# A change to a kernel

A Trainium2 kernel in raw Bass. Each change is traced through the code before it is run; then its result is given, and at the end why.

## The inputs

From the reference program:

~~~python
D_MODEL = 1024
BATCH = 1
SEQ = 1024
DEPTH = 1
D_MIX = D_MODEL
D_REC = D_MIX // 2
N_REC_BLOCKS = 8
REC_BLOCK = D_REC // N_REC_BLOCKS
CONV_WIDTH = 4
RGLRU_C = 8.0
D_ATT = D_MIX - D_REC
HEAD_DIM = 64
N_HEADS = D_ATT // HEAD_DIM
Q_BLOCK = 128
D_IN_PROJ = 2 * D_REC + 3 * D_ATT + N_HEADS
N_EXPERTS = 32
TOP_K = 4
D_EXPERT = D_MODEL
SWIGLU_LIMIT = 7.0
SWIGLU_ALPHA = 1.702
EXPERT_BLOCK = 128
EPS = 1e-6
kernel_name = "hybrid_rglru_fox_moe_layer"
_drawn_inputs = setup_inputs
def setup_inputs(seed: int = 0) -> dict:
    key = jax.random.key(seed)
    ks = jax.random.split(key, 24)
    f32 = jnp.float32
    L = DEPTH
    def nrm(k, shape, scale):
        return jax.random.normal(k, shape, f32) * scale
    a0 = jax.random.uniform(ks[9], (L, D_REC), f32, 0.9, 0.999)
    sig = a0 ** (1.0 / RGLRU_C)
    rg_lambda = jnp.log(sig) - jnp.log1p(-sig)
    return {
        "x": nrm(ks[0], (BATCH, SEQ, D_MODEL), 1.0),
        "ln1_w": 1.0 + nrm(ks[1], (L, D_MODEL), 0.02),
        "w_in": nrm(ks[2], (L, D_MODEL, D_IN_PROJ), D_MODEL ** -0.5),
        "conv_w": nrm(ks[3], (L, CONV_WIDTH, D_REC), CONV_WIDTH ** -0.5),
        "conv_b": nrm(ks[4], (L, D_REC), 0.02),
        "w_rg_a": nrm(ks[5], (L, N_REC_BLOCKS, REC_BLOCK, REC_BLOCK), REC_BLOCK ** -0.5),
        "b_rg_a": nrm(ks[6], (L, D_REC), 0.02),
        "w_rg_i": nrm(ks[7], (L, N_REC_BLOCKS, REC_BLOCK, REC_BLOCK), REC_BLOCK ** -0.5),
        "b_rg_i": nrm(ks[8], (L, D_REC), 0.02),
        "rg_lambda": rg_lambda,
        "b_forget": jax.random.uniform(ks[10], (L, N_HEADS), f32, 1.0, 4.0),
        "q_norm_w": 1.0 + nrm(ks[11], (L, HEAD_DIM), 0.02),
        "k_norm_w": 1.0 + nrm(ks[12], (L, HEAD_DIM), 0.02),
        "rec_out_norm_w": 1.0 + nrm(ks[13], (L, D_REC), 0.02),
        "attn_out_norm_w": 1.0 + nrm(ks[14], (L, D_ATT), 0.02),
        "w_out": nrm(ks[15], (L, D_MIX, D_MODEL), D_MIX ** -0.5),
        "ln2_w": 1.0 + nrm(ks[16], (L, D_MODEL), 0.02),
        "w_router": nrm(ks[17], (L, D_MODEL, N_EXPERTS), D_MODEL ** -0.5),
        "b_router": nrm(ks[18], (L, N_EXPERTS), 0.01),
        "w_gate_up": nrm(ks[19], (L, N_EXPERTS, D_MODEL, 2 * D_EXPERT), D_MODEL ** -0.5),
        "b_gate_up": nrm(ks[20], (L, N_EXPERTS, 2 * D_EXPERT), 0.02),
        "w_down": nrm(ks[21], (L, N_EXPERTS, D_EXPERT, D_MODEL), D_EXPERT ** -0.5),
        "b_down": nrm(ks[22], (L, N_EXPERTS, D_MODEL), 0.02),
    }
def setup_inputs(seed=0):
    import zlib
    import numpy as np
    out = dict(_drawn_inputs(seed))
    spreads = {}
    factors = {'b_rg_a': 4.714,
     'b_rg_i': 4.983,
     'q_norm_w': 2.759,
     'k_norm_w': 2.759,
     'b_gate_up': 6.825,
     'b_down': 7.832}
    for name, (base, spread) in spreads.items():
        noise = np.random.default_rng([zlib.crc32(name.encode()), seed]).standard_normal(out[name].shape)
        drawn = base * np.exp(spread * noise) if base else spread * noise
        out[name] = __import__('jax').numpy.asarray(drawn.astype(out[name].dtype))
    for name, factor in factors.items():
        out[name] = (out[name] * factor).astype(out[name].dtype)
    return out
~~~

## The kernel

This version passes the check below. Parts that the changes do not touch are left out, as marked.

~~~python
from contextlib import ExitStack
import concourse.bass as bass
from concourse import mybir
P = 128
D = 1024
S = 1024
T = S // P
KT = D // P
DR = 512
CT = DR // P
H, HD = 8, 64
TAPS = 4
E_, TOPK = 32, 4
CHUNK = 256
NB = CHUNK // P
WIDTHS = (256, 192, 176, 160, 144, 128, 112, 96)
NV = len(WIDTHS)
ITEMS = E_ + TOPK * S // CHUNK
# ... lines 19 to 24 left out
AX = mybir.AxisListType
KIB = 1024
# ... lines 27 to 30 left out
        self.eng, self.sem, self.n = eng, sem, 0
# ... lines 32 to 35 left out
def stage_a(nc, m, a):
    with ExitStack() as ctx:
        def at(name, shape, dt, off):
            return nc.alloc_sbuf_tensor_at("A_" + name, shape, dt, offset=m.base + off)
        def sem(name):
            m.done_sems.append(nc.alloc_semaphore(name="A_" + name))
            return m.done_sems[-1]
        def psum(name, shape):
            return ctx.enter_context(nc.psum_tensor("A_" + name, shape, F32))
# ... lines 45 to 48 left out
        w_st = [at(f"w_st{i}", [P, KT, P], F32, o + 4 * KIB * i) for i in range(3)]
        w_hi = [at(f"w_hi{i}", [P, KT, P], F32R, o + 4 * KIB * (3 + i)) for i in range(2)]
        w_lo = [at(f"w_lo{i}", [P, KT, P], F32R, o + 4 * KIB * (5 + i)) for i in range(2)]
# ... lines 52 to 93 left out
        w_in_s = [sem(f"w_in{i}") for i in range(3)]
# ... lines 95 to 128 left out
        def _(pool):
            for row, src in ((0, a.ln1_w[0]), (8, a.conv_w[0].rearrange("t c -> (t c)")), (24, a.conv_b[0]),
# ... lines 131 to 133 left out
                pool.dma_start(prm_rows[row:row + n, :], src.rearrange("(k p) -> k p", p=P)).then_inc(prm_in, 16)
            for row, src in ((40, a.q_norm_w), (41, a.k_norm_w)):
                for half in range(2):
                    pool.dma_start(prm_rows[row:row + 1, half * HD:(half + 1) * HD], src).then_inc(prm_in, 16)
# ... lines 138 to 163 left out
        def _(act):
            step = Chain(act, act_step)
            def split_hi(n):
                act.wait_ge(w_in_s[n % 3], 16 * (n // 3 + 1))
                if n < 16:
                    if n >= 2:
                        act.wait_ge(proj_s, n - 1)
                    act.activation(w_hi[n % 2][:], w_st[n % 3][:], ACT.Copy).then_inc(whi_s, 1)
                else:
                    if n == 16:
                        act.wait_ge(rec_s, CT)
                    act.activation(v_hi[:, :, (n - 16) * P:(n - 15) * P], w_st[n % 3][:], ACT.Copy).then_inc(whi_s, 1)
# ... lines 176 to 186 left out
            for g in range(2 * KT):
                k, half = g // 2, g % 2
                act.wait_ge(turned, g + 1)
                act.activation(h_hi[:, k, half * 512:(half + 1) * 512], p_in[g % 2][:, 0, :], ACT.Copy,
                               scale=ln1[:, k:k + 1]).then_inc(h_hi_s, 1)
            act.wait_ge(lam_abs, 1)
            act.activation(zexp[:, 0:CT], zabs[:, 0:CT], ACT.Exp, scale=-1.0).then_inc(lam_exp, 1)
            act.wait_ge(lam_one, 1)
            act.activation(zlog[:, 0:CT], zone[:, 0:CT], ACT.Ln).then_inc(lam_log, 1)
            act.activation(wf_hi[:], wf_st[:], ACT.Copy).then_inc(fhi_s, 1)
            for n in range(16):
# ... lines 198 to 201 left out
                if n < 8 and n % 2 == 0:
# ... lines 203 to 205 left out
                    act.activation(u_pad[:, TAPS - 1:TAPS - 1 + S], pin, ACT.Copy).then_inc(u_s, 1)
                elif n < 8:
# ... lines 208 to 218 left out
                    act.activation(rgate[:], rgate[:], ACT.Tanh, scale=decay_pos[:, c:c + 1]).then_inc(tanh_s, 1)
                    act.wait_ge(var_s, c + 1)
                    act.activation(denom[:], denom[:], ACT.Sqrt).then_inc(sqrt_s, 1)
                else:
# ... lines 223 to 227 left out
                    act.activation(m.qk[:, j, :], pin, ACT.Copy).then_inc(qk_s, 1)
# ... lines 229 to 235 left out
            for t in range(T):
                act.wait_ge(v_mm, t + 1)
                act.activation(m.v[:, t, :], p_in[(t // 2) % 2][:, t % 2, :], ACT.Copy).then_inc(v_act, 1)
            act.wait_ge(lam_abs, 2)
            act.activation(zexp, zabs, ACT.Exp, scale=-1.0).then_inc(lam_exp, 1)
# ... lines 241 to 243 left out
        def _(dve):
            step = Chain(dve, dve_step)
            def split_lo(n):
# ... lines 247 to 249 left out
                dve.tensor_tensor(lo, w_st[n % 3][:], f32(hi), ALU.subtract).then_inc(wlo_s, 1)
            def log1p_exp(w, turn):
                e, one, diff, mask, log = (q[:, 0:w] for q in (zexp, zone, zdiff, zmask, zlog))
                dve.wait_ge(lam_exp, turn)
                dve.tensor_scalar(one, e, 1.0, None, ALU.add).then_inc(lam_one, 1)
# ... lines 255 to 300 left out
            for n in range(16):
                split_lo(n + 2)
                c = n // 2
                if n < 8 and n % 2 == 0:
                    dve.wait_ge(u_s, c + 1)
                    for tap in range(TAPS):
                        src = u_pad[:, tap:tap + S]
# ... lines 308 to 348 left out
        def _(pe):
# ... lines 350 to 356 left out
            pe.transpose(p_g[1][:, 1, 0:50], prm_rows[0:50, :], m.ident[0:50, 0:50]).then_inc(prm_mm, 1)
# ... lines 358 to 428 left out
def stage_b(nc, m, a):
    with ExitStack() as ctx:
        def at(name, shape, dt, off):
            return nc.alloc_sbuf_tensor_at("B_" + name, shape, dt, offset=m.base + off)
        def sem(name):
            return ctx.enter_context(nc.semaphore("B_" + name))
# ... lines 435 to 516 left out
        def _(act):
            for n in range(NS):
# ... lines 519 to 523 left out
                if n % 2 == 0:
# ... lines 525 to 527 left out
                    act.activation(probs_t[n % 2][:, 0:L], p_t[:, 0:L], ACT.Copy).then_inc(turn_act, 1)
                if n in WO_AT:
                    k = WO_AT[n]
                    act.wait_ge(wo_in, 16 * (k + 1))
                    act.activation(m.wo_hi[:, k, :], wo_st[:], ACT.Copy).then_inc(wo_hi_s, 1)
        @block.vector
        def _(dve):
# ... lines 535 to 537 left out
            for g in range(2 * H):
# ... lines 539 to 542 left out
                dve.tensor_tensor_scan(out=c_key[:, h, half * 512:(half + 1) * 512], data0=ones[:],
                                       data1=p_s[g % 2][:, 0:512],
                                       initial=(c_key[:, h, 511:512] if half else 0.0),
                                       op0=ALU.mult, op1=ALU.add).then_inc(cs_s, 1)
            def subtract(n):
# ... lines 548 to 552 left out
                dve.tensor_tensor_reduce(out=scores[n % 3][:, 0:L], in0=p_s[n % 2][:, 0:L], in1=c_key[:, h, 0:L],
                                         scale=1.0, scalar=-3.0e38, op0=ALU.subtract, op1=ALU.max,
# ... lines 555 to 582 left out
def stage_c(nc, m, a):
    with ExitStack() as ctx:
        def at(name, shape, dt, off):
            return nc.alloc_sbuf_tensor_at("C_" + name, shape, dt, offset=m.base + off)
        def sem(name):
            return ctx.enter_context(nc.semaphore("C_" + name))
# ... lines 589 to 616 left out
        def _(sp):
            sp.dma_start(ln2_row[:], a.ln2_w[0:1, :].to_broadcast([P, D])).then_inc(in_s, 16)
            sp.dma_start(w_router[:], a.w_router[0].rearrange("(k p) n -> p k n", p=P)).then_inc(in_s, 16)
            sp.dma_start(br_row[:], a.b_router[0:1, :].to_broadcast([P, E_])).then_inc(in_s, 16)
# ... lines 621 to 635 left out
        def _(act):
# ... lines 637 to 648 left out
            for g in range(CT):
                act.wait_ge(rec_n, g + 1)
                act.activation(mix_hi[:, g, :], m.rec[:, g, :], ACT.Copy).then_inc(mix_hi_s, 1)
            for g in range(2 * CT):
                c, half = g % CT, g // CT
                act.wait_ge(turned, g + 1)
                act.activation(mix_hi[:, CT + c, half * 512:(half + 1) * 512], p_m[g % 2][:], ACT.Copy,
                               scale=att_w[:, c:c + 1]).then_inc(mix_hi_s, 1)
            for t in range(T):
# ... lines 658 to 670 left out
                act.activation(h2t[t % 2][:, 0:4, :].rearrange("p k n -> p (k n)"), p_m[0][:], ACT.Copy).then_inc(h2t_s, 1)
                act.activation(h2t[t % 2][:, 4:8, :].rearrange("p k n -> p (k n)"), p_m[1][:], ACT.Copy).then_inc(h2t_s, 1)
        @block.vector
        def _(dve):
# ... lines 675 to 700 left out
            def logits(t):
                dve.wait_ge(log_mm, t + 1)
                dve.tensor_tensor(m.logits[:, t, :], p_l[:], br_row[:], ALU.add).then_inc(log_s, 1)
            for t in range(T):
# ... lines 705 to 708 left out
                dve.tensor_tensor(x2[t % 2][:], p_o[t % 2][:], x_res[t % 2][:], ALU.add).then_inc(x2_s, 1)
# ... lines 710 to 719 left out
        def _(pe):
# ... lines 721 to 750 left out
            def turn(t):
# ... lines 752 to 756 left out
                for k in range(KT):
                    ins = pe.transpose(p_m[k // 4][:, (k % 4) * P:(k % 4 + 1) * P], h2[t % 2][:, k * P:(k + 1) * P],
                                       m.ident[:])
# ... lines 760 to 778 left out
def stage_d(nc, m, a):
    NI = ITEMS + 1
    SLOTB = NB * NI
# ... lines 782 to 788 stand in the diff
                n *= s_
            off = place[0]
            place[0] += -(-n // 64) * 64
            assert place[0] <= 186 * KIB
            return nc.alloc_sbuf_tensor_at("D_" + name, shape, dt, offset=m.base + off)
        def sem(name):
            return ctx.enter_context(nc.semaphore("D_" + name))
        top8, idx8 = at("top8", [P, T, 8], F32), at("idx8", [P, T, 8], U32)
        idx_f, ex, esum = at("idx_f", [P, TK], F32), at("ex", [P, T, TOPK], F32), at("esum", [P, T], F32)
        iota_e, iota_lo, iota_hi = at("iota_e", [P, E_], F32), at("iota_lo", [P, P], F32), at("iota_hi", [P, SLOTB], F32)
        row_no = at("row_no", [P, TK], F32)
        picked = at("picked", [P, TK, E_], F32)
        chosen, chosen_b = at("chosen", [P, T, E_], F32), at("chosen_b", [P, T, E_], BF16)
        tri, ones_b = at("tri", [P, P], BF16), at("ones_b", [P, P], BF16)
        cnt, full, rem, part = (at(n, [P, E_], F32) for n in ("cnt", "full", "rem", "part"))
        base_full, jump, full_rows = (at(n, [P, E_], F32) for n in ("base_full", "jump", "full_rows"))
        limit = at("limit", [P, NV + 1], F32)
        over = at("over", [P, NV + 1, E_], F32)
        kind, share, upto, start = (at(n, [P, NV, E_], F32) for n in ("kind", "share", "upto", "start"))
        ones_f = at("ones_f", [P, NV * E_], F32)
        item_no, eid, eid_i = at("item_no", [P, 1], F32), at("eid", [P, 1], F32), at("eid_i", [P, 1], I32)
        past_full = at("past_full", [P, T, E_], F32)
        place_in, slot_of = at("place_in", [P, T, E_], F32), at("slot_of", [P, TK, E_], F32)
# ... lines 812 to 815 left out
        bgu_rows, bd_rows = at("bgu_rows", [E_, 2 * D], F32), at("bd_rows", [E_, D], F32)
        p_pos = ctx.enter_context(nc.psum_tensor("D_p_pos", [P, T, E_], F32))
        p_cnt = ctx.enter_context(nc.psum_tensor("D_p_cnt", [P, E_], F32))
        p_tab = ctx.enter_context(nc.psum_tensor("D_p_tab", [P, 2, SLOTB], F32))
        p_b = ctx.enter_context(nc.psum_tensor("D_p_b", [P, 32, E_], F32))
        p_eid = ctx.enter_context(nc.psum_tensor("D_p_eid", [P, P], F32))
        dve_step, pool_step = sem("dve_step"), sem("pool_step")
# ... lines 823 to 834 stand in the diff
            for ap, pattern, base, mult in ((iota_e, [[1, E_]], 0, 0), (iota_lo, [[1, P]], 0, 0),
                                            (iota_hi, [[1, SLOTB]], 0, 0), (row_no, [[P, T], [S, TOPK]], 1, 1),
                                            (item_no, [[0, 1]], 0, 1), (limit, [[-16, NV + 1]], WIDTHS[1] + 16, 0)):
                step(pool.iota(ap[:], pattern=pattern, base=base, channel_multiplier=mult,
                               allow_small_or_imprecise_dtypes=True))
            step(pool.memset(ones_b[:], 1.0))
            step(pool.affine_select(out=tri[:], in_=ones_b[:], compare_op=ALU.is_gt, fill=0.0, base=0,
                                    pattern=[[1, P]], channel_multiplier=-1))
            step(pool.memset(limit[:, NV:NV + 1], 0.0))
# ... lines 844 to 846 left out
        def _(act):
# ... lines 848 to 850 left out
            act.activation(m.bias[:], p_b[:, 0:24, :].rearrange("p j e -> p e j"), ACT.Copy).then_inc(bias_s, 1)
        @block.vector
        def _(dve):
# ... lines 854 to 861 left out
            step(dve.tensor_tensor(picked[:], iota_e[:].unsqueeze(1).to_broadcast([P, TK, E_]),
                                   idx_f[:].unsqueeze(2).to_broadcast([P, TK, E_]), ALU.is_equal))
            step(dve.tensor_reduce(chosen[:], picked[:].rearrange("p (t k) e -> p t e k", k=TOPK), AX.X, ALU.add))
            dve.tensor_copy(chosen_b[:], chosen[:]).then_inc(chosen_s, 1)
            dve.wait_ge(ex_s, 1)
            step(dve.tensor_reduce(esum[:], ex[:], AX.X, ALU.add))
# ... lines 868 to 872 left out
            for q in range(2, S // CHUNK + 1):
                step(dve.tensor_scalar(part[:], cnt[:], float(q * CHUNK), None, ALU.is_ge))
                step(dve.tensor_tensor(full[:], full[:], part[:], ALU.add))
            step(dve.tensor_scalar(full_rows[:], full[:], float(CHUNK), None, ALU.mult))
            step(dve.tensor_tensor(rem[:], cnt[:], full_rows[:], ALU.subtract))
            step(dve.tensor_tensor(over[:], rem[:].unsqueeze(1).to_broadcast([P, NV + 1, E_]),
                                   limit[:].unsqueeze(2).to_broadcast([P, NV + 1, E_]), ALU.is_gt))
            step(dve.tensor_tensor(kind[:], over[:, 1:NV + 1, :], over[:, 0:NV, :], ALU.subtract))
            step(dve.tensor_copy(share[:], kind[:]))
            step(dve.tensor_tensor(share[:, 0, :], share[:, 0, :], full[:], ALU.add))
# ... lines 883 to 888 stand in the diff
            step(dve.tensor_tensor(start[:], start[:], kind[:], ALU.mult))
            step(dve.tensor_reduce(jump[:], start[:].rearrange("p v e -> p e v"), AX.X, ALU.add))
# ... lines 891 to 896 stand in the diff
            step(dve.tensor_tensor(place_in[:], place_in[:], past_full[:], ALU.add))
            step(dve.tensor_tensor(slot_of[:].rearrange("p (t k) e -> p t k e", k=TOPK),
                                   picked[:].rearrange("p (t k) e -> p t k e", k=TOPK),
                                   place_in[:].unsqueeze(2).to_broadcast([P, T, TOPK, E_]), ALU.mult))
            step(dve.tensor_reduce(dest[:], slot_of[:], AX.X, ALU.add))
            step(dve.tensor_copy(dest_i[:], dest[:]))
            step(dve.tensor_scalar(lo_i[:], dest_i[:], P - 1, None, ALU.bitwise_and))
# ... lines 904 to 907 left out
            for q in range(TK):
                dve.tensor_scalar(one_lo[:, q, :], iota_lo[:], lo_f[:, q:q + 1], None, ALU.is_equal)
                dve.tensor_scalar(val_hi[:, q, 0, :], iota_hi[:], hi_f[:, q:q + 1], row_no[:, q:q + 1],
# ... lines 911 to 925 stand in the diff
            step(dve.tensor_scalar(far[:], raw[:], 0.0, float(FAR), ALU.is_equal, ALU.mult))
            step(dve.scalar_tensor_tensor(out=ids_f[:], in0=raw[:], scalar=-1.0, in1=far[:], op0=ALU.add, op1=ALU.add))
            step(dve.tensor_copy(m.rows_out[:], ids_f[:]))
            step(dve.tensor_copy(ids_i[:], ids_f[:]))
            step(dve.tensor_scalar(ids_i[:], ids_i[:], S - 1, None, ALU.bitwise_and))
            step(dve.tensor_copy(ids_f[:], ids_i[:]))
            step(dve.tensor_tensor(ids_f[:], ids_f[:], far[:], ALU.add))
            step(dve.tensor_copy(m.rows_in[:], ids_f[:]))
        @block.tensor
        def _(pe):
            pe.wait_ge(bias_in, 32)
            for j in range(24):
                src = bgu_rows[:, j * P:(j + 1) * P] if j < 16 else bd_rows[:, (j - 16) * P:(j - 15) * P]
                ins = pe.transpose(p_b[:, j, :], src, m.ident[0:E_, 0:E_])
# ... lines 940 to 942 left out
            for t in range(T):
                ins = pe.matmul(p_pos[:, t, :], tri[:], chosen_b[:, t, :], start=True, stop=t == 0)
                for s_ in range(t):
                    ins = pe.matmul(p_pos[:, t, :], ones_b[:], chosen_b[:, s_, :], start=False, stop=s_ == t - 1)
            ins.then_inc(pos_mm, 1)
# ... lines 948 to 960 stand in the diff
    LOW = 2.0 ** -2
    LN_LOW, LN_HIGH = 2.0 ** -6, 100.0
    tag = "E" if fast else "G"
    NC = 12
    NG = 8
    CW = 256
# ... lines 967 to 979 stand in the diff
        o += 8 * RI
        if fast:
            x_hi, x_lo = (at(n, [P, KT, CHUNK], F16, (o + 4 * i) * KIB) for i, n in enumerate(("x_hi", "x_lo")))
# ... lines 983 to 986 left out
        rows = at("rows", [P, NB, D], F32, 144 * KIB)
        y_t = at("y_t", [P, KT, CHUNK], F32, 152 * KIB)
        y_rows = at("y_rows", [P, NB, D], F32, 160 * KIB)
        gate, sig, up = ([at(f"{n}{i}", [P, 2, CHUNK], F32, (168 + 4 * q + 2 * i) * KIB) for i in range(2)]
                         for q, n in enumerate(("gate", "sig", "up")))
# ... lines 992 to 995 left out
        total, total_all, peak, peak_min = (at(n, [P, NG], F32, 181 * KIB + 64 * i)
                                            for i, n in enumerate(("total", "total_all", "peak", "peak_min")))
        warm = at("warm", [P, 1], F32, 180 * KIB + 704)
        out_of = at("out_of", [P, 4], F32, 180 * KIB + 512)
        ln2 = at("ln2", [P, KT], F32, 180 * KIB + 576)
# ... lines 1001 to 1007 stand in the diff
        x_mm, x_hi_s, x_lo_s, y_mm = sem("x_mm"), sem("x_hi_s"), sem("x_lo_s"), sem("y_mm")
        gathered, scattered = sem("gathered"), sem("scattered")
        bias_s, gates_s, idx_s = sem("bias_s"), sem("gates_s"), sem("idx_s")
        cleared, gone_s, warm_s = sem("cleared"), sem("gone_s"), sem("warm_s")
# ... lines 1012 to 1017 stand in the diff
            return NP // (2 * blocks(w))
        def by_class(eng, n_items, body):
            if not fast:
# ... lines 1021 to 1024 left out
            for v, w in enumerate(WIDTHS):
                hi = eng.value_load(m.bounds[0:1, v:v + 1], min_val=0, max_val=ITEMS - 1)
# ... lines 1027 to 1031 left out
        def expert(eng, i):
            return eng.value_load(m.items[0:1, bass.ds(i, 1)], min_val=0, max_val=E_ - 1)
        def count(eng):
            return eng.value_load((m.n_items if fast else m.n_redo)[0:1, 0:1], min_val=1 if fast else 0, max_val=ITEMS - 1)
        def if_any(eng, n_items, body):
            if fast:
                body()
            else:
                with eng.If(n_items > 0):
                    body()
# ... lines 1042 to 1097 stand in the diff
                pool.sem_inc(gone_s, 1)
                for b in range(NB):
                    pool.indirect_dma_start(rows[:, b, :], None, m.h2_d, bass.IndirectOffsetOnAxis(ap=idx_in[:, b:b + 1], axis=0),
                                            bounds_check=token_max, oob_is_err=False).then_inc(gathered, 16)
            token_max, row_max = pool.to_reg(S - 1), pool.to_reg(TOPK * S - 1)
            def send(i):
                pool.wait_ge(y_rows_s, FREE + NP * i + 2)
                pool.sem_inc(gone_s, 1)
                for b in range(NB):
                    pool.indirect_dma_start(m.expert_d, bass.IndirectOffsetOnAxis(ap=idx_out[:, b:b + 1], axis=0),
                                            y_rows[:, b, :], None, bounds_check=row_max,
# ... lines 1109 to 1120 stand in the diff
                def body(i, w):
                    send(i)
                    pool.tensor_copy(gates[:], m.gates[:, bass.ds(i * NB, NB)]).then_inc(gates_s, 1)
                    pool.wait_ge(x_mm, NP * (i + 2))
                    pool.wait_ge(gathered, 16 * NB * (i + 2))
                    gather(i + 2, 2 * i + 3)
                    pool.wait_ge(scattered, 16 * NB * (i + 1))
                    pool.tensor_copy(idx_out[:], m.rows_out[:, bass.ds(i * NB, NB)]).then_inc(idx_s, 1)
# ... lines 1129 to 1131 left out
                pool.wait_ge(gathered, 16 * NB * (n_items + 2))
                pool.wait_ge(scattered, 16 * NB * (n_items + 1))
                pool.sem_inc(gone_s, 1)
            if_any(pool, n_items, run)
# ... lines 1136 to 1142 stand in the diff
                n = min(w - b * P, P)
                act.activation((x_hi if fast else x_f)[:, k0:k0 + 4, b * P:b * P + n],
                               p_t[g % 2][:].rearrange("p a (b n) -> p (a b) n", n=P)[:, :, 0:n], ACT.Copy, scale=SX
                               ).then_inc(x_hi_s, x_step(w))
            def y_part(i, j, nb):
                act.wait_ge(y_mm, NP * i + (j + 2) % NP + 1)
                if j == 0:
                    act.wait_ge(scattered, 16 * NB * (i + 1))
                act.wait_ge(gates_s, i + (2 if j < 2 else 1))
                for b in range(nb):
                    ins = act.activation(y_rows[:, b, j * CW:(j + 1) * CW], p_t[j % 2][:, b, :], ACT.Copy,
                                         scale=gates[:, b:b + 1])
                ins.then_inc(y_rows_s, 1)
            n_items = count(act)
# ... lines 1157 to 1163 stand in the diff
                def body(i, w):
                    def sigmoid(j):
                        act.wait_ge(gate_s, FREE + NP * i + j + 1)
                        act.activation(sig[j % 2][:, :, 0:w], gate[j % 2][:, :, 0:w], ACT.Sigmoid, scale=ALPHA / S1
                                       ).then_inc(sig_s, 1)
                    def y_bias(j):
                        if j == 0:
                            act.wait_ge(bias_s, i + 1)
                        act.wait_ge(d_mm, NP * i + j + 1)
                        for h in range(2):
                            ins = act.activation(y_t[:, 2 * j + h, 0:w], p_d[j % 2][:, h, 0:w], ACT.Identity,
                                                 bias=bias[:, 16 + 2 * j + h:17 + 2 * j + h], scale=1.0 / S1 / S1)
                        ins.then_inc(yt_s, 1)
                    act.wait_ge(warm_s, i + 1)
                    act.activation(warm[:], warm[:], ACT.Sigmoid).then_inc(warm_s, 1)
                    for c in range(NG):
                        if c % 2 == 1:
                            sigmoid(c // 2)
# ... lines 1182 to 1188 stand in the diff
                    for g in range(2 * blocks(w)):
                        x_part(i + 1, g, w)
                    for j in range(NP):
# ... lines 1192 to 1196 left out
                y_part(n_items, 3, NB)
            if_any(act, n_items, run)
        @block.vector
# ... lines 1200 to 1206 stand in the diff
                                  apply_absolute_value=True).then_inc(peak_s, 1)
            def fold(k):
                dve.wait_ge(fold_s, 2 * k)
                dve.wait_ge(peak_s, NG * k)
                dve.tensor_tensor(total_all[:], total_all[:], total[:], ALU.add).then_inc(fold_s, 1)
                dve.tensor_tensor(peak_min[:], peak_min[:], peak[:], ALU.min).then_inc(fold_s, 1)
            def x_part(i, g, w):
                dve.wait_ge(x_hi_s, NP * i + x_step(w) * (g + 1))
# ... lines 1215 to 1223 left out
            def run():
                if fast:
                    dve.memset(total_all[:], 0.0).then_inc(fold_s, 1)
                    dve.memset(peak_min[:], 1.0).then_inc(fold_s, 1)
                    for c in range(RI):
                        split_lo(c + 1, c)
                    for g in range(NP):
                        x_part(0, g, CHUNK)
                def body(i, w):
                    e = expert(dve, i)
                    dve.wait_ge(yt_s, FREE + NP * i)
                    of_expert = m.bias[:, bass.ds(e, 1), :].rearrange("p o j -> p (o j)")
                    dve.tensor_scalar(bias[:, 0:8], of_expert[:, 0:8], S1, None, ALU.mult)
                    dve.tensor_scalar(bias[:, 8:16], of_expert[:, 8:16], 1.0, S1, ALU.add, ALU.mult)
                    dve.tensor_copy(bias[:, 16:24], of_expert[:, 16:24]).then_inc(bias_s, 1)
                    def clip_gate(j):
                        if j == 0:
                            dve.wait_ge(bias_s, i + 1)
                        dve.wait_ge(gu_mm, NG * i + 2 * j + 1)
# ... lines 1243 to 1245 left out
                        ins.then_inc(gate_s, 1)
                    def gate_times_sig(j):
                        dve.wait_ge(sig_s, NP * i + j + 1)
                        dve.tensor_tensor(gate[j % 2][:, :, 0:w], gate[j % 2][:, :, 0:w], sig[j % 2][:, :, 0:w],
                                          ALU.mult).then_inc(prod_s, 1)
                    def clip_up(j):
                        dve.wait_ge(gu_mm, NG * i + 2 * j + 2)
# ... lines 1253 to 1256 left out
                        ins.then_inc(up_s, 1)
                    def product(j):
                        dve.wait_ge(prod_s, NP * i + j + 1)
                        dve.wait_ge(up_s, FREE + NP * i + j + 1)
                        if j == 0:
                            dve.wait_ge(d_mm, NP * i)
# ... lines 1263 to 1283 left out
                if fast:
# ... lines 1285 to 1297 left out
                    dve.tensor_reduce(ln2_peak[:], out_of[:], AX.X, ALU.add).then_inc(bad_s, 1)
# ... lines 1299 to 1303 left out
        def _(pe):
            def turn_rows(i, g, w, free):
# ... lines 1306 to 1308 left out
                for q in range(4):
                    k = 4 * (g % 2) + q
                    ins = pe.transpose(p_t[g % 2][:, q // 2, (q % 2) * P:(q % 2 + 1) * P],
                                       rows[:, g // 2, k * P:(k + 1) * P], m.ident[:])
                ins.then_inc(x_mm, x_step(w))
            def turn_y(i, j, w):
                nb = blocks(w)
                if j < 2:
                    pe.wait_ge(yt_s, FREE + NP * i + j + 1)
                    pe.wait_ge(x_out_s, NP * (i + 1) + x_step(w) * (2 * nb - 1 + j))
                else:
                    pe.wait_ge(yt_s, FREE + NP * i + j - 3)
                    pe.wait_ge(y_rows_s, FREE + NP * i + j - 3)
                for b in range(nb):
                    for h in range(2):
                        ins = pe.transpose(p_t[j % 2][:, b, h * P:(h + 1) * P],
                                           y_t[:, 2 * j + h, b * P:(b + 1) * P], m.ident[:])
                ins.then_inc(y_mm, 1)
            n_items = count(pe)
            def run():
                for g in range(NP):
                    turn_rows(0, g, CHUNK, lambda: pe.wait_ge(x_out_s, g - 1) if g >= 2 else None)
                def body(i, w):
                    def split_chunk(c, banks):
                        for h in range(2):
                            for k in range(KT):
                                o_ = banks[:, h, 0:w]
                                wh = w_hi[c % RI][:, k, h * P:(h + 1) * P]
                                wl = w_lo[c % RI][:, k, h * P:(h + 1) * P]
# ... lines 1338 to 1340 left out
                                ins = pe.matmul(o_, wl, x_hi[:, k, 0:w], start=False, stop=k == KT - 1,
                                                skip_group_check=True)
                        ins.then_inc(gu_mm, 1)
# ... lines 1344 to 1350 stand in the diff
                    pe.wait_ge(x_out_s, NP * (i + 1))
                    for c in range(NG):
                        j = c // 2
                        pe.wait_ge(gate_s if c % 2 == 0 else up_s, NP * i + j + 1)
                        banks = (p_g if c % 2 == 0 else p_u)[j % 2]
                        if fast:
# ... lines 1357 to 1363 stand in the diff
                    for g in range(2):
                        turn_rows(i + 1, g, w, lambda: pe.wait_ge(y_rows_s, FREE + NP * i + 1 + g))
# ... lines 1366 to 1377 stand in the diff
                            whole_chunk(c, p_d[0], a_f, 6, KT)
                            for g in range(2, 2 * blocks(w)):
                                turn_rows(i + 1, g, w, lambda: pe.wait_ge(x_out_s, NP * (i + 1) + g - 1))
# ... lines 1381 to 1387 stand in the diff
                            turn_y(i, j - 2, w)
                by_class(pe, n_items, body)
                turn_y(n_items, 2, CHUNK)
                turn_y(n_items, 3, CHUNK)
                if fast:
# ... lines 1393 to 1395 left out
def stage_f(nc, m, a):
    with ExitStack() as ctx:
        R = 3
        def at(name, shape, dt, off):
            return nc.alloc_sbuf_tensor_at("F_" + name, shape, dt, offset=m.base + off)
        def sem(name):
            return ctx.enter_context(nc.semaphore("F_" + name))
        part = [at(f"part{i}", [P, TOPK + 1, D], F32, 20 * KIB * i) for i in range(R)]
# ... lines 1404 to 1406 left out
        block = ctx.enter_context(nc.Block())
        @block.sync
        def _(sp):
            for t in range(T):
# ... lines 1411 to 1413 left out
                sp.dma_start(part[t % R][:, 0:TOPK, :], m.expert_d.rearrange("(k s) d -> s k d", k=TOPK)[r]
                             ).then_inc(loaded[t % R], 16)
                sp.dma_start(part[t % R][:, TOPK, :], m.x2_d[r, :]).then_inc(loaded[t % R], 16)
        @block.scalar
        def _(act):
            for t in range(T):
                act.wait_ge(sum_s, t + 1)
                act.dma_start(a.out[0, t * P:(t + 1) * P, :], part[t % R][:, 0, :]).then_inc(stored[t % R], 16)
# ... lines 1422 to 1424 left out
        def _(dve):
            step = Chain(dve, step_s)
            for t in range(T):
# ... lines 1428 to 1431 left out
                dve.tensor_tensor(q[:, 0, :], q[:, 0, :], q[:, 4, :], ALU.add).then_inc(sum_s, 1)
class Memory:
    pass
def build(nc, a, stages="ABCDEF"):
    m = Memory()
    m.done_sems = []
    m.base = -(-nc.sbuf_base // 64) * 64
    def at(name, shape, dt, off):
        return nc.alloc_sbuf_tensor_at(name, shape, dt, offset=m.base + off)
# ... lines 1441 to 1445 left out
    m.wo_lo = at("wo_lo", [P, KT, D], F32R, 168 * KIB)
    o = 204 * KIB
    m.ident = at("ident", [P, P], F32, o)
# ... lines 1449 to 1454 left out
    m.logits = at("logits", [P, T, E_], F32, 202 * KIB)
    m.x2_d = nc.dram_tensor("x2_rows", (S, D), F32).ap()
    m.expert_d = nc.dram_tensor("expert_rows", (TOPK * S, D), F32).ap()
    m.h2_d = nc.dram_tensor("h2_rows", (S, D), F32).ap()
    NI = ITEMS + 1
    o = 188 * KIB
    m.bias = at("bias", [P, E_, 24], F32, o)
    m.rows_in = at("rows_in", [P, NB * NI], U32, o + 3 * KIB)
    m.rows_out = at("rows_out", [P, NB * NI], U32, o + 3 * KIB + 512)
    m.gates = at("gates", [P, NB * NI], F32, o + 4 * KIB)
    m.items = at("items", [1, NI + 1], I32, o + 4 * KIB + 512)
    m.bounds = at("bounds", [1, NV], I32, o + 5 * KIB)
    m.n_items = m.bounds[:, NV - 1:NV]
# ... lines 1468 to 1470 left out
    if "A" in stages:
        stage_a(nc, m, a)
        nc.clear_and_free_semaphores(m.done_sems)
        with nc.Block():
            pass
    if "B" in stages:
# ... lines 1477 to 1487 stand in the diff
_INS = ["x", "ln1_w", "w_in", "conv_w", "conv_b", "w_rg_a", "b_rg_a", "w_rg_i", "b_rg_i", "rg_lambda", "b_forget",
        "q_norm_w", "k_norm_w", "rec_out_norm_w", "attn_out_norm_w", "w_out", "ln2_w", "w_router", "b_router",
        "w_gate_up", "b_gate_up", "w_down", "b_down"]
def kernel(**inputs):
# ... lines 1492 to 1500 left out
    args.out = nc.dram_tensor("out", (1, S, D), F32, kind="ExternalOutput").ap()
# ... lines 1502 to 1504 left out
~~~

## The check

Each version is built for the chip and then run in the instruction-level simulator with its race detector on. The run must end, and the outputs must be finite and agree with the reference within bounds. A version can fail by a data race, a semaphore race, a deadlock, NaN or inf, wrong values, a read of memory that it has not written, or a refusal by the build. The simulator fills memory that was never written with NaN and refuses most reads of bytes that still belong to an earlier tile.

## Change 1, to the kernel above

~~~diff
--- before.py
+++ after.py
@@ -782,7 +782,7 @@
     FAR = 8193
     TK = T * TOPK
     with ExitStack() as ctx:
-        place = [0]
+        place = [16 * NSLOT * KIB]
         def at(name, shape, dt):
             n = 4
             for s_ in shape[1:]:
@@ -823,12 +823,16 @@
         consts, gap_s, ex_s, chosen_s, pos_mm, lo_s, tab_mm = (sem(n) for n in (
             "consts", "gap_s", "ex_s", "chosen_s", "pos_mm", "lo_s", "tab_mm"))
         bias_in, bias_mm, bias_s = sem("bias_in"), sem("bias_mm"), sem("bias_s")
-        eid_s, eid_mm = sem("eid_s"), sem("eid_mm")
+        eid_s, eid_mm, items_s = sem("eid_s"), sem("eid_mm"), sem("items_s")
         block = ctx.enter_context(nc.Block())
         @block.sync
         def _(sp):
             sp.dma_start(bgu_rows[:], a.b_gate_up[0]).then_inc(bias_in, 16)
             sp.dma_start(bd_rows[:], a.b_down[0]).then_inc(bias_in, 16)
+            sp.wait_ge(items_s, 1)
+            e = sp.value_load(m.items[0:1, 0:1], min_val=0, max_val=E_ - 1)
+            for q in range(NSLOT):
+                sp.dma_start(m.w_st[q][:], weights_of(a, e, q)).then_inc(m.w_in[q], 16)
         @block.gpsimd
         def _(pool):
             step = Chain(pool, pool_step)
@@ -883,6 +887,13 @@
             step(dve.tensor_tensor_scan(out=upto[:].rearrange("p v e -> p (v e)"), data0=ones_f[:],
                                         data1=share[:].rearrange("p v e -> p (v e)"), initial=0.0,
                                         op0=ALU.mult, op1=ALU.add))
+            step(dve.tensor_scalar(over[:, 0:NV, :].rearrange("p v e -> p (v e)"), upto[:].rearrange("p v e -> p (v e)"),
+                                   item_no[:, 0:1], None, ALU.is_le))
+            step(dve.tensor_reduce(eid[:], over[:, 0:NV, :].rearrange("p v e -> p (v e)"), AX.X, ALU.add))
+            step(dve.tensor_copy(eid_i[:], eid[:]))
+            step(dve.tensor_scalar(eid_i[:], eid_i[:], E_ - 1, None, ALU.bitwise_and))
+            dve.tensor_copy(eid[:], eid_i[:]).then_inc(eid_s, 1)
+            step(dve.tensor_copy(m.bounds[:], upto[0:1, :, E_ - 1]))
             step(dve.tensor_tensor(start[:], upto[:], share[:], ALU.subtract))
             step(dve.tensor_scalar(base_full[:], start[:, 0, :], float(CHUNK), None, ALU.mult))
             step(dve.tensor_tensor(start[:, 0, :], start[:, 0, :], full[:], ALU.add))
@@ -891,6 +902,8 @@
             step(dve.scalar_tensor_tensor(out=jump[:], in0=jump[:], scalar=float(CHUNK), in1=base_full[:],
                                           op0=ALU.mult, op1=ALU.subtract))
             step(dve.tensor_tensor(jump[:], jump[:], full_rows[:], ALU.subtract))
+            dve.wait_ge(eid_mm, 1)
+            dve.tensor_copy(m.items[:], p_eid[0:1, 0:NI + 1]).then_inc(items_s, 1)
             step(dve.tensor_tensor(past_full[:], p_pos[:], full_rows[:].unsqueeze(1).to_broadcast([P, T, E_]), ALU.is_ge))
             step(dve.tensor_tensor(place_in[:], p_pos[:], base_full[:].unsqueeze(1).to_broadcast([P, T, E_]), ALU.add))
             step(dve.tensor_tensor(past_full[:], past_full[:], jump[:].unsqueeze(1).to_broadcast([P, T, E_]), ALU.mult))
@@ -911,15 +924,6 @@
                                   ALU.is_equal, ALU.mult)
                 dve.tensor_scalar(val_hi[:, q, 1, :], iota_hi[:], hi_f[:, q:q + 1], ex_q[:, q:q + 1],
                                   ALU.is_equal, ALU.mult).then_inc(lo_s, 1)
-            step(dve.tensor_scalar(over[:, 0:NV, :].rearrange("p v e -> p (v e)"), upto[:].rearrange("p v e -> p (v e)"),
-                                   item_no[:, 0:1], None, ALU.is_le))
-            step(dve.tensor_reduce(eid[:], over[:, 0:NV, :].rearrange("p v e -> p (v e)"), AX.X, ALU.add))
-            step(dve.tensor_copy(eid_i[:], eid[:]))
-            step(dve.tensor_scalar(eid_i[:], eid_i[:], E_ - 1, None, ALU.bitwise_and))
-            dve.tensor_copy(eid[:], eid_i[:]).then_inc(eid_s, 1)
-            step(dve.tensor_copy(m.bounds[:], upto[0:1, :, E_ - 1]))
-            dve.wait_ge(eid_mm, 1)
-            step(dve.tensor_copy(m.items[:], p_eid[0:1, 0:NI + 1]))
             dve.wait_ge(tab_mm, 1)
             step(dve.tensor_copy(m.gates[:], p_tab[:, 1, :]))
             step(dve.tensor_copy(raw[:], p_tab[:, 0, :]))
@@ -948,13 +952,21 @@
             for t in range(T):
                 ins = pe.matmul(p_cnt[:], ones_b[:], chosen_b[:, t, :], start=t == 0, stop=t == T - 1)
             ins.then_inc(pos_mm, 1)
+            pe.wait_ge(eid_s, 1)
+            pe.matmul(p_eid[0:1, :], eid[:], m.ident[:], start=True, stop=True).then_inc(eid_mm, 1)
             for q in range(TK):
                 pe.wait_ge(lo_s, q + 1)
                 ins = pe.matmul(p_tab[:].rearrange("p a b -> p (a b)"), one_lo[:, q, :],
                                 val_hi[:, q, :, :].rearrange("p a b -> p (a b)"), start=q == 0, stop=q == TK - 1)
             ins.then_inc(tab_mm, 1)
-            pe.wait_ge(eid_s, 1)
-            pe.matmul(p_eid[0:1, :], eid[:], m.ident[:], start=True, stop=True).then_inc(eid_mm, 1)
+NSLOT = 6
+def weights_of(a, e, q):
+    n = 512
+    if q < 4:
+        src = a.w_gate_up[0][bass.ds(e, 1), :, (q % 2) * D + (q // 2) * n:(q % 2) * D + (q // 2 + 1) * n]
+    else:
+        src = a.w_down[0][bass.ds(e, 1), :, (q - 4) * n:(q - 3) * n]
+    return src.rearrange("o (k p) n -> p (o k) n", p=P)
 def stage_e(nc, m, a, fast):
     SW, SX = (2.0 ** 8, 2.0 ** 4) if fast else (1.0, 2.0 ** 12)
     S1 = SW * SX
@@ -967,13 +979,17 @@
     RI = 4
     NP = 4
     FREE = 2
+    def slot(c):
+        return (c // 4) * 2 + c % 2 if c < NG else 4 + (c - NG) // 2
+    def part(c):
+        return (c // 2) % 2 if c < NG else c % 2
     with ExitStack() as ctx:
         def at(name, shape, dt, off):
             return nc.alloc_sbuf_tensor_at(tag + "_" + name, shape, dt, offset=m.base + off)
         def sem(name):
             return ctx.enter_context(nc.semaphore(tag + "_" + name))
-        w_st = [at(f"w_st{i}", [P, KT, CW], F32, 8 * KIB * i) for i in range(NC)]
-        o = 8 * NC
+        w_st = m.w_st if fast else [at(f"w_st{i}", [P, KT, 2 * CW], F32, 16 * KIB * i) for i in range(NSLOT)]
+        o = 16 * NSLOT
         if fast:
             w_hi = [at(f"w_hi{i}", [P, KT, CW], F16, (o + 4 * i) * KIB) for i in range(RI)]
             w_lo = [at(f"w_lo{i}", [P, KT, CW], F16, (o + 4 * (RI + i)) * KIB) for i in range(RI)]
@@ -1001,7 +1017,7 @@
         ln2_peak = at("ln2_peak", [P, 1], F32, 180 * KIB + 640)
         p_g, p_u, p_d, p_t = ([ctx.enter_context(nc.psum_tensor(f"{tag}_{n}{i}", [P, 2, 256], F32)) for i in range(2)]
                               for n in ("p_g", "p_u", "p_d", "p_t"))
-        w_in = [sem(f"w_in{i}") for i in range(NC)]
+        w_in = m.w_in if fast else [sem(f"w_in{i}") for i in range(NSLOT)]
         hi_s, lo_s, gu_mm, d_mm = sem("hi_s"), sem("lo_s"), sem("gu_mm"), sem("d_mm")
         gate_s, up_s, yt_s, y_rows_s = sem("gate_s"), sem("up_s"), sem("yt_s"), sem("y_rows_s")
         sig_s, prod_s, a_s = sem("sig_s"), sem("prod_s"), sem("a_s")
@@ -1012,6 +1028,8 @@
         peak_s, fold_s, ln2_in, judge_s, bad_s, bad_mm = (sem(n) for n in (
             "peak_s", "fold_s", "ln2_in", "judge_s", "bad_s", "bad_mm"))
         x_out_s = x_lo_s if fast else x_hi_s
+        def staged(c):
+            return w_st[slot(c)][:, :, part(c) * CW:(part(c) + 1) * CW]
         def blocks(w):
             return -(-w // P)
         def x_step(w):
@@ -1042,56 +1060,49 @@
         block = ctx.enter_context(nc.Block())
         @block.sync
         def _(sp):
-            def load(e, c):
-                if c < NG:
-                    j, up_half = c // 2, c % 2
-                    src = a.w_gate_up[0][bass.ds(e, 1), :, up_half * D + j * CW:up_half * D + (j + 1) * CW]
-                else:
-                    src = a.w_down[0][bass.ds(e, 1), :, (c - NG) * CW:(c - NG + 1) * CW]
-                sp.dma_start(w_st[c][:], src.rearrange("o (k p) n -> p (o k) n", p=P)).then_inc(w_in[c], 16)
+            def load(e, q):
+                sp.dma_start(w_st[q][:], weights_of(a, e, q)).then_inc(w_in[q], 16)
             if fast:
                 sp.dma_start(ln2[:], a.ln2_w[0].rearrange("(p k) -> p k", k=KT)).then_inc(ln2_in, 16)
             n_items = count(sp)
             def run():
-                e0 = expert(sp, 0)
-                for c in range(NC):
-                    load(e0, c)
                 if fast:
                     e1 = expert(sp, 1)
-                    for c in range(RI):
-                        sp.wait_ge(lo_s, c + 1)
-                        load(e1, c)
+                    sp.wait_ge(lo_s, 3)
+                    load(e1, 0)
+                    sp.wait_ge(lo_s, 4)
+                    load(e1, 1)
+                else:
+                    e0 = expert(sp, 0)
+                    for q in range(NSLOT):
+                        load(e0, q)
                 with sp.Fori(0, n_items - 1) as i:
                     e_next = expert(sp, i + 1)
                     if fast:
                         e_later = expert(sp, i + 2)
-                        for c in range(RI, NG):
-                            sp.wait_ge(lo_s, NG * i + c + 1)
-                            load(e_next, c)
-                        for c in range(RI):
-                            sp.wait_ge(lo_s, NG * i + NG + c + 1)
-                            load(e_later, c)
+                        sp.wait_ge(lo_s, NG * i + 7)
+                        load(e_next, 2)
+                        sp.wait_ge(lo_s, NG * i + 8)
+                        load(e_next, 3)
+                        sp.wait_ge(lo_s, NG * i + NG + 3)
+                        load(e_later, 0)
+                        sp.wait_ge(lo_s, NG * i + NG + 4)
+                        load(e_later, 1)
                     else:
-                        for c in range(NG):
+                        for q, c in enumerate((2, 3, 6, 7)):
                             sp.wait_ge(gu_mm, NG * i + c + 1)
-                            load(e_next, c)
-                    for c in range(NG, NC):
-                        sp.wait_ge(d_mm, NP * i + c - NG + 1)
-                        load(e_next, c)
+                            load(e_next, q)
+                    sp.wait_ge(d_mm, NP * i + 2)
+                    load(e_next, 4)
+                    sp.wait_ge(d_mm, NP * i + 4)
+                    load(e_next, 5)
                 once, ahead = sp.snap(16 * n_items), sp.snap(16 * n_items + 16)
-                for c in range(NC):
-                    sp.wait_ge(w_in[c], ahead if fast and c < RI else once)
+                for q in range(NSLOT):
+                    sp.wait_ge(w_in[q], ahead if fast and q < 2 else once)
                 sp.sem_inc(gone_s, 1)
             if_any(sp, n_items, run)
         @block.gpsimd
         def _(pool):
-            pool.memset(rows[:], 0.0).then_inc(cleared, 1)
-            pool.wait_ge(cleared, 1)
-            pool.memset(y_rows[:], 0.0).then_inc(cleared, 1)
-            pool.wait_ge(cleared, 2)
-            for s_ in (gate_s, up_s, yt_s, y_rows_s):
-                pool.memset(y_t[:], 0.0).then_inc(s_, FREE)
-                pool.wait_ge(s_, FREE)
             def gather(i, k):
                 pool.tensor_copy(idx_in[:], m.rows_in[:, bass.ds(i * NB, NB)]).then_inc(idx_s, 1)
                 pool.wait_ge(idx_s, k)
@@ -1109,12 +1120,21 @@
                                             oob_is_err=False).then_inc(scattered, 16)
             n_items = count(pool)
             def run():
+                pool.memset(rows[:], 0.0).then_inc(cleared, 1)
+                pool.wait_ge(cleared, 1)
+                gather(0, 1)
                 pool.memset(idx_out[:], TOPK * S).then_inc(cleared, 1)
-                pool.wait_ge(cleared, 3)
+                pool.wait_ge(cleared, 2)
                 pool.memset(warm[:], 0.0).then_inc(warm_s, 1)
                 pool.wait_ge(warm_s, 1)
                 pool.memset(gates[:], 0.0).then_inc(gates_s, 1)
-                gather(0, 1)
+                pool.wait_ge(gates_s, 1)
+                pool.memset(y_t[:], 0.0).then_inc(yt_s, FREE)
+                pool.wait_ge(yt_s, FREE)
+                pool.memset(y_rows[:], 0.0).then_inc(y_rows_s, FREE)
+                pool.wait_ge(y_rows_s, FREE)
+                pool.sem_inc(gate_s, FREE)
+                pool.sem_inc(up_s, FREE)
                 pool.wait_ge(x_mm, NP)
                 pool.wait_ge(gathered, 16 * NB)
                 gather(1, 2)
@@ -1136,7 +1156,7 @@
         @block.scalar
         def _(act):
             def split_hi(c):
-                act.activation(w_hi[c % RI][:], w_st[c % NG][:], ACT.Copy, scale=SW).then_inc(hi_s, 1)
+                act.activation(w_hi[c % RI][:], staged(c % NG), ACT.Copy, scale=SW).then_inc(hi_s, 1)
             def x_part(i, g, w):
                 act.wait_ge(x_mm, NP * i + x_step(w) * (g + 1))
                 k0, b = 4 * (g % 2), g // 2
@@ -1157,7 +1177,7 @@
             def run():
                 if fast:
                     for c in range(RI):
-                        act.wait_ge(w_in[c], 16)
+                        act.wait_ge(w_in[slot(c)], 16)
                         split_hi(c)
                 for g in range(NP):
                     x_part(0, g, CHUNK)
@@ -1182,7 +1202,7 @@
                         act.wait_ge(gu_mm, NG * i + c + 1)
                         if fast:
                             cc = c + RI
-                            act.wait_ge(w_in[cc % NG], 16 * (i + cc // NG + 1))
+                            act.wait_ge(w_in[slot(cc % NG)], 16 * (i + cc // NG + 1))
                             split_hi(cc)
                         if c < 2:
                             y_part(i, 2 + c, NB)
@@ -1200,7 +1220,7 @@
         def _(dve):
             def split_lo(k, c):
                 dve.wait_ge(hi_s, k)
-                dve.scalar_tensor_tensor(out=w_lo[c % RI][:], in0=w_st[c % NG][:], scalar=SW, in1=w_hi[c % RI][:],
+                dve.scalar_tensor_tensor(out=w_lo[c % RI][:], in0=staged(c % NG), scalar=SW, in1=w_hi[c % RI][:],
                                          op0=ALU.mult, op1=ALU.subtract,
                                          accum_out=total[:, c % NG:c % NG + 1]).then_inc(lo_s, 1)
                 dve.tensor_reduce(peak[:, c % NG:c % NG + 1], w_hi[c % RI][:, :, 0:8], AX.XY, ALU.max,
@@ -1344,7 +1364,7 @@
                     def whole_chunk(c, banks, x, k0=0, k1=KT):
                         for h in range(2):
                             for k in range(k0, k1):
-                                ins = pe.matmul(banks[:, h, 0:w], w_st[c][:, k, h * P:(h + 1) * P], x[:, k, 0:w],
+                                ins = pe.matmul(banks[:, h, 0:w], staged(c)[:, k, h * P:(h + 1) * P], x[:, k, 0:w],
                                                 start=h == 0 and k == 0, stop=k == KT - 1, skip_group_check=True)
                         if k1 == KT:
                             ins.then_inc(gu_mm if c < NG else d_mm, 1)
@@ -1357,7 +1377,7 @@
                             pe.wait_ge(lo_s, NG * i + c + 1)
                             split_chunk(c, banks)
                         else:
-                            pe.wait_ge(w_in[c], 16 * (i + 1))
+                            pe.wait_ge(w_in[slot(c)], 16 * (i + 1))
                             whole_chunk(c, banks, x_f)
                         if c < 2:
                             turn_y(i, 2 + c, CHUNK)
@@ -1366,12 +1386,12 @@
                     for j in range(4):
                         c = NG + j
                         if j < 2:
-                            pe.wait_ge(w_in[c], 16 * (i + 1))
+                            pe.wait_ge(w_in[slot(c)], 16 * (i + 1))
                             pe.wait_ge(yt_s, NP * i + j + 1)
                         if j == 0:
                             pe.wait_ge(a_s, NP * i + 3)
                             whole_chunk(c, p_d[0], a_f, 0, 6)
-                            pe.wait_ge(w_in[c + 1], 16 * (i + 1))
+                            pe.wait_ge(w_in[slot(c + 1)], 16 * (i + 1))
                             pe.wait_ge(yt_s, NP * i + 2)
                             whole_chunk(c + 1, p_d[1], a_f, 0, 6)
                             pe.wait_ge(a_s, NP * i + 4)
@@ -1381,7 +1401,7 @@
                         elif j == 1:
                             whole_chunk(c, p_d[1], a_f, 6, KT)
                         else:
-                            pe.wait_ge(w_in[c], 16 * (i + 1))
+                            pe.wait_ge(w_in[slot(c)], 16 * (i + 1))
                             pe.wait_ge(yt_s, NP * i + j + 1)
                             whole_chunk(c, p_d[j % 2], a_f)
                         if j >= 2:
@@ -1477,11 +1497,14 @@
         stage_b(nc, m, a)
     if "C" in stages:
         stage_c(nc, m, a)
-    if "D" in stages:
-        stage_d(nc, m, a)
-    if "E" in stages:
-        stage_e(nc, m, a, True)
-        stage_e(nc, m, a, False)
+    with ExitStack() as ctx:
+        m.w_st = [at(f"E_w_st{q}", [P, KT, 512], F32, 16 * KIB * q) for q in range(NSLOT)]
+        m.w_in = [ctx.enter_context(nc.semaphore(f"E_w_in{q}")) for q in range(NSLOT)]
+        if "D" in stages:
+            stage_d(nc, m, a)
+        if "E" in stages:
+            stage_e(nc, m, a, True)
+            stage_e(nc, m, a, False)
     if "F" in stages:
         stage_f(nc, m, a)
     return m
~~~

### Trace

1. Hunks in order.
   - `place` in stage D starts at 16 * NSLOT KiB.
   - D gains `items_s`. Its SP queue reads `m.items` and issues six loads into `m.w_st[q]`, counted on `m.w_in[q]`.
   - On D's DVE the `over`/`eid`/`bounds` block moves up before `start`, and the `m.items` copy moves before `past_full`, signalling `items_s`.
   - On D's PE the `p_eid` matmul moves before the `p_tab` loop.
   - `NSLOT` and `weights_of` are new.
   - Stage E gets `slot`, `part` and `staged`, with six 16 KiB slots in place of twelve of 8 KiB.
   - SP load thresholds on `lo_s`, `gu_mm` and `d_mm` change.
   - Pool start-up moves into `run` and is reordered.
   - ACT, DVE and PE use `staged(c)`, and ACT and PE wait on `w_in[slot(c)]`.
   - `build` allocates `m.w_st` and `m.w_in` around D and E.

2. Space in D. The base is 96 KiB and the bound 186 KiB, which leaves 92160 bytes. The printed tiles before the gap (`top8` to `slot_of`) come to about 22800. `bgu_rows` and `bd_rows` add 12288. Lines 812 to 815 are left out, but their tiles are named by use: `one_lo` 32 x 128 x 4 = 16384, `val_hi` 32 x 2 x 98 x 4 = 25088, and small [P, 98] and [P, 32] tiles of some 3 KiB. The sum is near 80000 bytes, about 12 KiB below the bound. `NSLOT` is a module name read only at call time.

3. Do D's early loads hit live bytes? `m.w_st` covers 0 to 96 KiB; D's own tiles now start at 96 KiB. `m.bias` through `m.bounds` lie from 188 KiB up, `m.logits` at 202 and `m.ident` at 204. Stage E's other tiles start at `o = 96`, equal to the old 8 * 12. Loads still flying when E starts therefore overlap none of E's other tiles. E's readers wait on `w_in`.

4. D's DVE block. `over` is rewritten after `kind` has read it and each is a `step`. `upto` is complete by then. `eid` is written with `eid_s`, and nothing later on DVE rewrites it. `item_no` comes from the same pool chain as `limit`, already used above. `dve.wait_ge(eid_mm, 1)` follows the `eid_s` increment, so the order is DVE `eid_s`, PE matmul, `eid_mm`, DVE copy. Does PE block earlier? Its `pos_mm` matmuls come first and need only `chosen_b`, which DVE produced before. There is no cycle.

5. Bank question: can PE write `p_tab` while DVE reads `p_eid`? PE's next instruction waits `lo_s >= 1`, incremented by DVE after the items copy in its strict FIFO queue. The two accesses cannot overlap, whichever banks they hold.

6. `m.items` readers. SP waits `items_s >= 1` before `value_load`, which the copy itself raises. The copy is no longer a `step`, but SP's wait carries its completion into the end of the block.

7. Slot map. c = 0..7 gives slots 0,1,0,1,2,3,2,3 and parts 0,0,1,1,0,0,1,1. c = 8..11 gives 4,4,5,5 with parts 0,1,0,1. Chunk 2 (gate, j = 1, columns 256 to 511) is slot 0 part 1, and `weights_of` for q = 0 loads gate columns 0 to 511. Chunk 7 (up, j = 3) is slot 3 part 1, loaded from D + 512. Chunk 11 is slot 5 part 1, down columns 768 to 1023. All agree. `staged(c)` is [P, 8, 256], matching `w_hi`.

8. Fast reload of slots 0 and 1. Before the loop, `lo_s >= 3` means chunks 0, 1 and 2 are split; slot 0's readers are 0 and 2. `lo_s >= 4` covers chunk 3. The ACT reads precede, as `split_lo` waits `hi_s`. In the loop, item i's chunk c gives `lo_s` = 8i + c + 1. Slot 2's last reader is chunk 6, so 8i + 7; slot 3's is 8i + 8. Slot 0 for item i+1 needs 8i + 11 = `NG * i + NG + 3`. Each matches.

9. Counts on `w_in`. D gives slot 0 its 16. ACT at i = 0, c = 4 has cc = 8 and waits `w_in[0] >= 32`, met by the e1 load. At c = 0, cc = 4 waits `w_in[2] >= 16`, D's load. Each reload is issued only after a reader has waited for the prior full count, so two loads never share a slot in flight. The DMA page of the Trainium skill warns that two DMAs on one semaphore can fill each other's count; that overlap is absent. At the end slots 2 to 5 hold 16n and slots 0 and 1 hold 16n + 16, matching `once` and `ahead`.

10. Down slots. PE finishes j = 0 then j = 1, so `d_mm >= 4i + 2` frees slot 4, and 4i + 4 frees slot 5. SP reaches these after `lo_s` 8i + 12, whose split needs item i+1's slots 0 and 1, already loaded, and `gu_mm` 8i + 8. No cycle appears for i = 0, a middle i, or the last i = n - 2.

11. Redo pass. Pairs (0,2), (1,3), (2,6), (3,7) wait `gu_mm` 8i + 3, 4, 7, 8, the last reader of each slot. `G_w_st` reuses 0 to 96 KiB after E's final `w_in` waits.

12. Pool start-up, the delicate hunk. `y_rows` is now cleared after `gates_s` is raised. Could ACT's `y_part(0, 2)` write `y_rows` before the memset? It waits `y_mm >= 1`, from PE `turn_y(0, 2)`, which waits `y_rows_s >= FREE - 1 = 1`; only the memset can supply that. For `y_t`, PE waits `yt_s >= 1`, and ACT's first write follows `d_mm >= 1`, behind PE's `yt_s >= 1`. Both are ordered.

13. `gate_s` and `up_s` now rise by `sem_inc` of 2. The PSUM page of the Trainium skill warns that a sequencer increment is no completion signal for a preceding engine instruction. Here pool has already waited `yt_s` and `y_rows_s`, and these two credits guard only initially free banks. DVE cannot raise `gate_s` first, since its `gu_mm` needs PE past `gate_s >= 1`; the same holds for `up_s` at c = 1.

14. `cleared` now reaches 2, and the printed wait is 2. `rows` is cleared and waited before `gather(0, 1)`. `idx_out` is set before the body's `send`. `idx_s` still runs 1, 2, 3. Moving these inside `run` leaves a skipped redo without credits, but the printed users of those credits are inside `run` too. Whether a left-out line waits on `cleared` is not shown.

15. Lifetime. `m.w_in` outlives D and E and is released after the redo pass, with E having waited for every count. The Trainium skill does not say whether a released semaphore is cleared; its position matches the exits of stages B to F.

16. Weighing. The riskiest new access is the load in D that crosses into E, closed by `act.wait_ge(w_in[slot(c)], 16)` and by the disjoint 96 KiB base. Next is the `y_rows` clear, closed by PE's `y_rows_s` wait. No fault stands in the printed lines; a pass is expected.

Verdict before the run: it passes the check (chance of passing: 82 in 100).

### Result

The version passed the check. It also gave the right result on a Trainium2 chip.

## Why change 1 passed

A near version read memory that it had not written, or went out of bounds:

~~~text
RuntimeError: Attempt to read data for sbuf tensor E_w_st0_5555 (id: 139) accessed memory that's potentially conflicting with
  - D_w_first0_5073 (line 827, 
~~~

From that version to this one:

~~~diff
--- before.py
+++ after.py
@@ -825,6 +825,4 @@
         bias_in, bias_mm, bias_s = sem("bias_in"), sem("bias_mm"), sem("bias_s")
         eid_s, eid_mm, items_s = sem("eid_s"), sem("eid_mm"), sem("items_s")
-        w_first = [nc.alloc_sbuf_tensor_at(f"D_w_first{q}", [P, KT, 512], F32, offset=m.base + 16 * KIB * q)
-                   for q in range(NSLOT)]
         block = ctx.enter_context(nc.Block())
         @block.sync
@@ -835,5 +833,5 @@
             e = sp.value_load(m.items[0:1, 0:1], min_val=0, max_val=E_ - 1)
             for q in range(NSLOT):
-                sp.dma_start(w_first[q][:], weights_of(a, e, q)).then_inc(m.w_in[q], 16)
+                sp.dma_start(m.w_st[q][:], weights_of(a, e, q)).then_inc(m.w_in[q], 16)
         @block.gpsimd
         def _(pool):
@@ -991,5 +989,5 @@
         def sem(name):
             return ctx.enter_context(nc.semaphore(tag + "_" + name))
-        w_st = [at(f"w_st{i}", [P, KT, 2 * CW], F32, 16 * KIB * i) for i in range(NSLOT)]
+        w_st = m.w_st if fast else [at(f"w_st{i}", [P, KT, 2 * CW], F32, 16 * KIB * i) for i in range(NSLOT)]
         o = 16 * NSLOT
         if fast:
@@ -1501,4 +1499,5 @@
         stage_c(nc, m, a)
     with ExitStack() as ctx:
+        m.w_st = [at(f"E_w_st{q}", [P, KT, 512], F32, 16 * KIB * q) for q in range(NSLOT)]
         m.w_in = [ctx.enter_context(nc.semaphore(f"E_w_in{q}")) for q in range(NSLOT)]
         if "D" in stages:
~~~

The place where it could most easily have broken is the hand-over of the first expert's weights from stage D to stage E. Stage D's SP queue now issues `sp.dma_start(m.w_st[q][:], weights_of(a, e, q)).then_inc(m.w_in[q], 16)`, and stage E reads those bytes through `staged(c)` after `act.wait_ge(w_in[slot(c)], 16)`. The check refuses most reads of bytes that still belong to an earlier tile. The line that keeps it right is `w_st = m.w_st if fast else [...]`: writer and reader use one tensor, allocated once in `build` as `E_w_st{q}`.

The near version wrote the same addresses through `w_first`, named `D_w_first{q}`, and stage E allocated its own `w_st` at the same offsets. Its message names exactly that pair: a read of `E_w_st0_5555` conflicts with `D_w_first0_5073`. The semaphores were already shared there, so ordering was not what failed; ownership of the bytes was. This rule comes from the check and the message. That run says nothing of a chip; addresses and counts were equal, so harm there is unlikely, but not run.

The redo pass allocates `G_w_st` over the same bytes and refills them with its own `load(e0, q)` before reading.

The trace in hindsight. Steps 3, 7 and 9 decided it: disjoint bytes, matching slot and part, and counts that separate the loads. None asks which tensor name owns the bytes that E reads, the point on which the near version fell; step 16 names the crossing access but closes it with the semaphore and the base.

Step 2's "some 3 KiB" and "The sum is near 80000 bytes" are estimates and not shown false: lines 812 to 815 are left out, so neither can be recounted. Step 4 is false in "need only `chosen_b`": the `pos_mm` matmuls also read `tri[:]` and `ones_b[:]`, which the pool queue writes; those writes do not wait on the moved lines, so its finding of no cycle stands. Step 14 also leaves an unseen wait open. The pass settles the space, the left-out waits on `cleared`, and the release that step 15 left open, for the simulator.

To carry over. When a load moves into an earlier stage, check that the later stage reads the bytes through the same tensor the load wrote, as well as that the semaphore counts carry over; equal addresses under a second name were refused here.
